# A change to a kernel

A Trainium2 kernel in raw Bass for eight cores. Each change is traced through the code before it is run; then its result is given, and at the end why.

## The inputs

From the reference program:

~~~python
D_MODEL = 1024
BATCH = 8
SEQ = 2048
DEPTH = 2
DEC_BATCH = 128
DEC_SEQ = 8
PAST_LEN = 16384
PAGE_SIZE = 128
MIX = D_MODEL
W_A = MIX // 4
W_B = MIX // 4
W_C = MIX // 4
W_D = MIX - W_A - W_B - W_C
K_A = 3
H_B = 4
DV = W_B // H_B
DK = DV // 2
GATE_RANK = 16
GATE_TAU = 16.0
GLA_CHUNK = 16
K_C = 31
H_D = 4
D_CHUNK = 128
D_FF = 4 * D_MODEL
ALPHA = (2 * DEPTH) ** 0.25
BETA = (8 * DEPTH) ** -0.25
LN_EPS = 1e-5
SEG = (3 * W_A, H_B * DK, H_B * DK, W_B, W_B, GATE_RANK, 2 * W_C, 2 * W_D)
IN_COLS = int(sum(SEG))
SPLIT_AT = tuple(int(s) for s in np.cumsum(SEG)[:-1])
kernel_name = 'hymba_style_conv_gla_conformer_gmlp_step'
def setup_inputs(seed: int = 0) -> dict:
    key = jax.random.key(seed)
    ks = jax.random.split(key, 32)
    def nrm(k, shape, s):
        return jax.random.normal(k, shape, jnp.float32) * s
    return {
        'x_prompt': nrm(ks[0], (BATCH, SEQ, D_MODEL), 1.0),
        'x_sample': nrm(ks[1], (DEC_BATCH, DEC_SEQ, D_MODEL), 1.0),
        'state_conv_a': nrm(ks[2], (DEPTH, DEC_BATCH, K_A - 1, W_A), 1.0),
        'state_gla': nrm(ks[3], (DEPTH, DEC_BATCH, H_B, DK, DV), 0.5),
        'state_conv_c': nrm(ks[4], (DEPTH, DEC_BATCH, K_C - 1, W_C), 0.5),
        'w_in': nrm(ks[5], (DEPTH, D_MODEL, IN_COLS), D_MODEL ** -0.5),
        'a_conv_w': nrm(ks[6], (DEPTH, K_A, W_A), K_A ** -0.5),
        'b_gate_w2': nrm(ks[7], (DEPTH, GATE_RANK, H_B * DK), GATE_RANK ** -0.5),
        'b_gate_b': nrm(ks[8], (DEPTH, H_B * DK), 0.01),
        'b_norm_g': 1.0 + nrm(ks[9], (DEPTH, W_B), 0.01),
        'c_conv_w': nrm(ks[10], (DEPTH, K_C, W_C), K_C ** -0.5),
        'c_conv_b': nrm(ks[11], (DEPTH, W_C), 0.01),
        'c_ln_g': 1.0 + nrm(ks[12], (DEPTH, W_C), 0.01),
        'c_ln_b': nrm(ks[13], (DEPTH, W_C), 0.01),
        'd_ln_g': 1.0 + nrm(ks[14], (DEPTH, W_D), 0.01),
        'd_ln_b': nrm(ks[15], (DEPTH, W_D), 0.01),
        'd_ws': nrm(ks[16], (DEPTH, H_D, D_CHUNK, D_CHUNK), D_CHUNK ** -0.5),
        'd_bs': 1.0 + nrm(ks[17], (DEPTH, H_D, D_CHUNK), 0.01),
        'w_out': nrm(ks[18], (DEPTH, MIX, D_MODEL), BETA * MIX ** -0.5),
        'ln1_g': 1.0 + nrm(ks[19], (DEPTH, D_MODEL), 0.01),
        'ln1_b': nrm(ks[20], (DEPTH, D_MODEL), 0.01),
        'w_ff1': nrm(ks[21], (DEPTH, D_MODEL, D_FF), D_MODEL ** -0.5),
        'w_ff2': nrm(ks[22], (DEPTH, D_FF, D_MODEL), BETA * D_FF ** -0.5),
        'ln2_g': 1.0 + nrm(ks[23], (DEPTH, D_MODEL), 0.01),
        'ln2_b': nrm(ks[24], (DEPTH, D_MODEL), 0.01),
    }
~~~

## The kernel

This version passes the check below. Parts that the changes do not touch are left out, as marked.

~~~python
import os
import numpy as np
import ml_dtypes
from contextlib import ExitStack
import concourse.bass as bass
import concourse.mybir as mybir
from concourse.bass_utils import run_bass_kernel_spmd
F32 = mybir.dt.float32
BF16 = mybir.dt.bfloat16
ALU = mybir.AluOpType
AF = mybir.ActivationFunctionType
AX = mybir.AxisListType
# ... lines 13 to 19 stand in the diff
SMP = 2
MSTART = -0.1
FSTART = 0.0
# ... lines 23 to 29 stand in the diff
def I(name, *a, **k):
    return lambda e: getattr(e, name)(*a, **k)
class Op:
    __slots__ = ("eng", "fns", "reads", "writes", "deps", "signal", "cnt", "dkey", "didx", "cost",
                 "lat", "nbytes", "key", "tab", "seq", "left", "succ", "ready", "order", "edges", "beg", "fin", "alt", "held", "adj")
    def __init__(self, eng, fns, reads, writes, dkey, cost, lat, nbytes, tab):
        self.eng = eng
        self.fns = fns
# ... lines 38 to 43 left out
        self.dkey = dkey
# ... lines 45 to 58 left out
class Prog:
# ... lines 60 to 69 left out
    def add(self, eng, fns, reads=(), writes=(), dkey=None, cost=100.0, lat=60.0, nbytes=0, tab=None):
# ... lines 71 to 74 left out
        if not isinstance(fns, list):
            fns = [fns]
# ... lines 77 to 104 left out
    def pe(self, mms, reads=(), writes=()):
        cost = sum(c for _, c in mms)
        return self.add("pe", [f for f, _ in mms], reads, writes, cost=cost, lat=200.0)
    def act(self, fn, reads=(), writes=(), n=512, tab=None):
        return self.add("act", fn, reads, writes, cost=190.0 + 0.833 * n, lat=60.0, tab=TABLES.get(tab))
    def dve(self, fn, reads=(), writes=(), n=512, rate=1.1):
        return self.add("dve", fn, reads, writes, cost=140.0 + rate * n, lat=60.0)
    def either(self, afn, vfn, reads=(), writes=(), n=512, rate=1.1):
        op = self.act(afn, reads, writes, n)
        op.alt = ("dve", [vfn], 140.0 + rate * n)
        return op
    def pool(self, fn, reads=(), writes=(), n=64):
        return self.add("pool", fn, reads, writes, cost=800.0 + 2.3 * n, lat=60.0)
    def dma(self, q, out, in_, reads=(), writes=(), dkey=None, nbytes=65536, **kw):
        cost = 1300.0 if q == "pool" else 70.0
        return self.add(q, I("dma_start", out=out, in_=in_, **kw), reads, writes, dkey=(q, dkey), cost=cost,
                        lat=3000.0, nbytes=nbytes)
# ... lines 122 to 274 left out
    def emit(self, block):
        emap = {"pe": "tensor", "act": "scalar", "dve": "vector", "pool": "gpsimd", "sp": "sync"}
        prog = self
        def mk(ename):
            def body(eng):
                waited = {}
                for op in prog.ops[ename]:
                    need = {}
                    for d in op.edges:
                        if d.dkey is not None:
                            s = prog.dsem[d.dkey]
                            v = 16 * d.didx
                            k = ("d", d.dkey)
                        else:
                            s = prog.esem[d.eng]
                            v = d.cnt
                            k = ("e", d.eng)
                        if need.get(k, (None, 0))[1] < v:
                            need[k] = (s, v)
                    for k, (s, v) in need.items():
                        if waited.get(k, 0) >= v:
                            continue
                        eng.wait_ge(s, v)
                        waited[k] = v
                    for f in op.fns:
                        ins = f(eng)
                    if op.dkey is not None:
                        ins.then_inc(prog.dsem[op.dkey], 16)
                    elif op.signal:
                        ins.then_inc(prog.esem[ename], 1)
                if ename == "sp":
                    for k, lst in prog.dkeys.items():
                        v = 16 * len(lst)
                        if waited.get(("d", k), 0) < v:
                            eng.wait_ge(prog.dsem[k], v)
            return body
# ... lines 311 to 323 left out
    def k(self, lo=0, hi=None):
        if hi is None:
            hi = self.n
        b0 = self.boff + lo * self.esz
        b1 = self.boff + hi * self.esz
        return [(self.ns, g) for g in range(b0 // GR, (b1 - 1) // GR + 1)]
    def ap(self, off, dims, parts=128, p0=0):
        return bass.AP(self.t, p0 * self.pstride + self.off + off, [[self.pstride, parts]] + [list(d) for d in dims])
    def c(self, c0, n, parts=128, p0=0):
        return self.ap(c0, [[1, n]], parts, p0)
    def sub(self, lo, n):
        return Buf(self.t, self.pstride, self.off + lo, n, self.esz, self.ns, self.boff + lo * self.esz)
def mm(out, lhsT, rhs, n, start, stop, fp32=False, **kw):
    c = max(n, 56) / 2.4 + 2.5
    return (I("matmul", out, lhsT, rhs, start=start, stop=stop, **kw), c * 4 if fp32 else c)
# ... lines 339 to 341 left out
def build_program():
    nc = bass.Bass("TRN2", target_bir_lowering=False)
    def din(name, shape, dt=F32):
        return nc.dram_tensor(name, shape, dt, kind="ExternalInput")
    def dout(name, shape):
        return nc.dram_tensor(name, shape, F32, kind="ExternalOutput")
    def dint(name, shape, dt):
        return nc.dram_tensor(name, shape, dt, kind="Internal")
# ... lines 350 to 359 left out
    gw2_d = din("gw2", [2, 16, 128])
# ... lines 361 to 384 left out
    def DAP(t, off, dims):
        return bass.AP(t, off, [list(d) for d in dims])
    st = ExitStack()
    with st:
        P = Prog(nc)
        def mk(name, n, dt):
            t = st.enter_context(nc.sbuf_tensor("s_" + name, [128, n], dt))
            esz = 4 if dt == F32 else 2
            return Buf(t, n, 0, n, esz, name, 0)
        NTX = 640
        xbMs = [mk("xbM%d" % i, 8 * (512, NTX)[i == SMP % 2], BF16) for i in range(2)]
        xbF = mk("xbF", 8 * NTX, BF16)
        ymixs = [mk("ymix%d" % i, 8 * (512, NTX)[i == SMP % 2], BF16) for i in range(2)]
        hbuf = mk("hbuf", 8 * NTX, BF16)
        accr = [mk("acc%d" % i, 1024, F32) for i in range(6)]
        fring = [mk("fr%d" % i, 4096, BF16) for i in range(3)]
        mring = [mk("mr%d" % i, WCOLS, BF16) for i in range(2)]
        lngs = [mk("lng%d" % i, 2048, F32) for i in range(2)]
# ... lines 403 to 409 stand in the diff
        trilb = mk("trilb", 128, BF16)
        sblkb = mk("sblkb", 128, BF16)
        hm4 = mk("hm4", 4, F32)
        bmk = mk("bmk", 256, BF16)
        rmask = mk("rmask", 256, BF16)
        tokm = mk("tokm", 16, F32)
        cvec = mk("cvec", 2 * NCV, F32)
        ngb = mk("ngb", 2, F32)
        gw2 = mk("gw2", 128, F32)
        dlng = mk("dlng", 2 * 256, F32)
# ... lines 420 to 428 stand in the diff
        scr_t = st.enter_context(nc.sbuf_tensor("scr", [128, SCRB // 2], BF16))
        scr_h = {BF16: scr_t, F32: scr_t.bitcast(F32)}
        class Arena:
# ... lines 432 to 436 left out
            def carve(self, n, dt):
                esz = 4 if dt == F32 else 2
                b0 = (self.top + 63) // 64 * 64
                self.top = b0 + n * esz
                assert self.top <= self.size, ("scratch overflow", self.top)
                return Buf(self.hs[dt], self.size // esz, b0 // esz, n, esz, self.ns, b0)
# ... lines 443 to 449 left out
            def c(self, c0, n, parts=128, p0=0):
                return self.f.c(c0, n, parts, p0)
            def ap(self, off, dims, parts=128, p0=0):
                return self.f.ap(off, dims, parts, p0)
            def k(self, *a):
                return self.key
        banks = [Bank(i) for i in range(8)]
        ctr = {"M": 0, "F": 0, "ev": 0}
        def mbank():
            ctr["M"] += 1
            return banks[ctr["M"] % 4]
# ... lines 461 to 463 left out
        def evac(out_ap, in_ap, reads, writes, n, eng=None):
            P.either(I("activation", out_ap, in_ap, AF.Copy), I("tensor_copy", out_ap, in_ap), reads, writes, n)
        MT = [[(1024, 1552)], [(512, 1024)], [(0, 512)], [(1552, 2064)], [(2064, 2576)]]
        def w_src(l, ti):
            if ti < 5:
                parts, o = [], 0
# ... lines 470 to 485 left out
        def w_load(kind, S, l, ti):
# ... lines 487 to 497 left out
            parts, n = w_src(l, ti)
# ... lines 499 to 517 left out
        def w_next(ti, gate):
            parts, n = w_src(1, ti)
# ... lines 520 to 525 left out
        def cload(buf, src, q="sp", parts=128, dims=None):
            P.dma(q, buf.ap(0, dims if dims else [[1, buf.n]], parts=parts), src, [], buf.k(), dkey=("c", buf.ns))
# ... lines 528 to 530 left out
        for c in range(4):
            P.dma("sp", accr[c].c(0, 1024), DAP(xp_d, c * 128 * 1024, [[1024, 128], [1, 1024]]), [], accr[c].k(),
                  dkey=("acc", c), nbytes=1 << 19)
        def consts():
            cload(cvec, DAP(cvec_d, 0, [[NCV, 128], [128 * NCV, 2], [1, NCV]]), dims=[[NCV, 2], [1, NCV]])
            cload(rmask, rmask_d.ap())
            cload(hm4, hm4_d.ap())
            for l in range(2):
                P.dve(I("tensor_scalar", ngb.c(l, 1), cvec.c(l * NCV + 6, 1), -1.0, None, ALU.mult),
                      cvec.k(), ngb.k(), 1)
            cload(bmk, bm_d.ap(), "pool")
            cload(trilb, tril_d.ap(), "pool")
# ... lines 543 to 551 stand in the diff
            cload(dlng, DAP(dln_d, l * 512, [[0, 128], [1, 512]]))
            cload(dbias, DAP(dbt_d, l * 4 * 128 * 128, [[128, 128], [128 * 128, 4], [1, 128]]), dims=[[128, 4], [1, 128]])
            wst = lngs[1].sub(0, 1024) if l == 0 else Arena(27 * 1024).carve(8 * 128, F32)
            P.dma("sp", wst.ap(0, [[128, 8], [1, 128]]), DAP(dwst_d, l * 8 * 128 * 128, [[128, 128], [128 * 128, 8], [1, 128]]),
# ... lines 556 to 558 left out
        def rsqrt_small(out_ap, var_ap, tmp, n, reads, writes):
            P.dve(I("tensor_scalar", tmp.c(0, n), var_ap, 1.0, EPS, ALU.mult, ALU.add), reads, tmp.k(0, n), n)
# ... lines 561 to 569 left out
        def emit_M(S, l):
            has_s = S == SMP
            last = S == NSB - 1
            xb_i = mcnt[0] % 2
            xbM = xbMs[xb_i]
            ymix = ymixs[xb_i]
            XS = xbM.n // 8
            mcnt[0] += 1
            nP = 512
            NT = nP + (128 if has_s else 0)
            NCH = NT // 128
            TT = [(0, 512, "p")] + ([(512, 128, "s")] if has_s else [])
            cv = lambda col: cvec.c(l * NCV + col, 1)
            def chs(t0, n):
                return range(t0 // 128, (t0 + n) // 128)
            def kx(t0, n):
                return [("xbM", xb_i, c) for c in chs(t0, n)]
            def ky(part, t0, n):
                return [("ym", xb_i, part, c) for c in chs(t0, n)]
            def mm_fm(wb, nco, cc0, ccn, t0, n, pb, k2=()):
                P.pe([mm(pb.c(0, n, parts=ccn), wb.ap(kc * nco + cc0, [[1, ccn]]), xbM.c(kc * XS + t0, n), n,
                         kc == 0, kc == 7) for kc in range(8)], wb.k() + kx(t0, n) + list(k2), pb.k())
# ... lines 592 to 594 left out
            def cview(buf, j, L, H, t0, n, kind, shift=0):
                if kind == "p":
                    return buf.ap(j * L + t0 + shift, [[1, n]])
                return buf.ap(j * L + H + nP + shift, [[H + 8, 16], [1, 8]])
            def kcv(buf, j, L, H, t0, n, kind, lo, hi):
                if kind == "p":
                    return buf.k(j * L + t0 + lo, j * L + t0 + n + hi)
                return buf.k(j * L + H + nP, j * L + H + nP + 16 * (H + 8))
            def tview(buf, base, n, kind):
                if kind == "p":
                    return buf.ap(base, [[1, n]])
                return buf.ap(base, [[8, 16], [1, 8]])
# ... lines 607 to 613 left out
            for c in range(NCH):
                if l == 0 and S == 0:
                    s_ = hbuf.sub(1024 * c, 1024)
                    P.act(I("activation", s_.c(0, 512), acc_of(S, l, c).c(0, 512), AF.Copy), acc_of(S, l, c).k(), s_.k(0, 512), 512)
                    P.dve(I("tensor_copy", s_.c(512, 512), acc_of(S, l, c).c(512, 512)), acc_of(S, l, c).k(), s_.k(512, 1024), 512)
                    sk = s_.k()
                else:
                    s_ = ymix.sub(c * 1024, 1024)
                    sk = sorted({("ym", xb_i, e // XS, e % XS // 128) for e in range(c * 1024, c * 1024 + 1024, 128)})
                    P.dma("sp", s_.c(0, 1024), DAP((xb0_d, xb1_d)[l], gid(S, c) * 128 * 1024, [[1024, 128], [1, 1024]]),
                          [("xb0", S, c // 4)] if l == 0 else [("xb1", gid(S, c))], sk, dkey=("xin", c), nbytes=1 << 18)
                pb = mbank()
                P.pe([tr(pb.b.c(fc * 128, 128), s_.c(fc * 128, 128), identb.c(0, 128), 128) for fc in range(8)],
# ... lines 627 to 633 stand in the diff
            keT = arB.carve(NT, BF16)
            gsb = arB.carve(2 * NT, BF16)
            vtm = arB.carve(NCH * 256, BF16)
            ketm = arB.carve(NCH * 128, BF16)
            elast = arB.carve(32, F32)
# ... lines 639 to 642 left out
            zlr = arB.carve(NT, F32)
# ... lines 644 to 649 left out
            Sbdb = arB.carve(4 * 256, BF16)
            arT = Arena(mT)
            mQ = arB.top
            sq_ = [arB.carve(512, F32) for _ in range(2)]
            arQ = Arena(mQ)
# ... lines 655 to 665 stand in the diff
                      pb.k() + ngb.k(), kt, n, AF.Exp)
                P.act(I("activation", B3.c(t0, n), B3.c(t0, n), AF.Ln, bias=1.0, scale=1.0), kt, kt, n, AF.Ln)
                for c in chs(t0, n):
                    P.dve(I("tensor_tensor_scan", B4.c(c * 128, 128), rmask.c(0 if c < 4 else 128, 128), B3.c(c * 128, 128), 0.0,
                            ALU.mult, ALU.add), rmask.k() + B3.k(c * 128, c * 128 + 128), B4.k(c * 128, c * 128 + 128), 128, 2.1)
                P.act(I("activation", B3.c(t0, n), B4.c(t0, n), AF.Exp, scale=-1.0 / 16.0), k4, kt, n, AF.Exp)
                P.act(I("activation", B4.c(t0, n), B4.c(t0, n), AF.Exp, scale=1.0 / 16.0), k4, k4, n, AF.Exp)
                if kind == "p":
                    P.dve(I("tensor_copy", elast.ap(0, [[1, 4]]), B3.ap(127, [[128, 4]])), kt, elast.k(), 4)
                else:
                    P.dve(I("tensor_copy", elast.ap(8, [[1, 16]]), B3.ap(512 + 7, [[8, 16]])), kt, elast.k(), 16)
            pairs = [(0, 2), (2, 2)] + ([(4, 1)] if has_s else [])
# ... lines 678 to 689 left out
            ar = Arena(16 * 1024 if has_s else 20 * 1024 + 512)
# ... lines 691 to 752 left out
            if has_s or last:
# ... lines 754 to 761 left out
                if has_s:
                    P.dma("sp", DAP(nas_d, l * 32 * 256, [[256, 32], [1, 256]]), stg_a.c(0, 256, parts=32), stg_a.k(), [], dkey="nas")
                else:
                    P.dma("sp", DAP(nap_d, l * 512, [[256, 2], [1, 256]]), stg_a.c(0, 256, parts=2), stg_a.k(), [], dkey="nap")
            for h in range(4):
                P.either(I("activation", keTm.c(h * NT, NT), keT.c(0, NT), AF.Copy, scale=hm4.c(h, 1)),
                         I("tensor_scalar", keTm.c(h * NT, NT), keT.c(0, NT), hm4.c(h, 1), None, ALU.mult),
                         keT.k() + hm4.k(), keTm.k(h * NT, h * NT + NT), NT, 0.4)
            for (t0, n, kind) in TT:
                pb = mbank()
                c0 = t0 // 128
# ... lines 773 to 779 stand in the diff
                     keTm.k() + qeT.k(c * 128, c * 128 + 128), pa.k())
                mk_ = trilb if kind == "p" else sblkb
                t_, a_ = ta_[0], attm[c % 2]
                evac(t_.c(0, 512), pa.c(0, 512), pa.k(), t_.k(), 512)
# ... lines 784 to 786 left out
            def intra(po, o, c, a_):
                return [mm(po.c(o + h * 64, 64), a_.c(h * 128, 128), vtm.c(c * 256 + h * 64, 64), 64, False, h == 3,
                           skip_group_check=True) for h in range(4)]
            def finish(po, c, m, pi):
# ... lines 791 to 793 left out
                P.dve(I("tensor_reduce", ss.c(s0, m * 4), sq.ap(0, [[64, m * 4], [1, 64]]), AX.X, ALU.add),
                      sq.k(0, m * 256), ss.k(), m * 256)
                P.dve(I("tensor_scalar", ss.c(s0, m * 4), ss.c(s0, m * 4), 1.0 / 64.0, EPS, ALU.mult, ALU.add), ss.k(), ss.k(), 8)
# ... lines 797 to 799 left out
                pt = mbank()
                P.pe([tr(pt.b.c((j * m + i) * 128, 128), on.c(i * 256 + j * 128, 128), identb.c(0, 128), 128)
                      for j in range(2) for i in range(m)], on.k(0, m * 256) + identb.k(), pt.k())
                for j in range(2):
                    P.dve(I("scalar_tensor_tensor", ymix.c((2 + j) * XS + c * 128, m * 128), pt.b.c(j * m * 128, m * 128),
# ... lines 805 to 811 stand in the diff
                pd = mbank()
                P.pe([mm(pd.c(0, 256), ketm.c(c * 128, 128), vtm.c(c * 256, 256), 256, True, True)],
                     ketm.k(c * 128, c * 128 + 128) + vtm.k(c * 256, c * 256 + 256), pd.k())
# ... lines 815 to 824 stand in the diff
                P.pe([mm(po.c(o, 256), qeT.c(c * 128, 128), Sbdb.c(c * 256, 256), 256, True, False, skip_group_check=True)]
                     + intra(po, o, c, a_),
                     qeT.k(c * 128, c * 128 + 128) + Sbdb.k(c * 256, c * 256 + 256) + a_.k() + vtm.k(c * 256, c * 256 + 256), po.k())
                if o:
                    finish(po, c - 1, 2, c // 2)
# ... lines 830 to 836 stand in the diff
                S0b = [arT.carve(4 * 256, BF16) for _ in range(2)]
                ketms = [arQ.carve(4 * 128, BF16) for _ in range(2)]
                qeTs = [arQ.carve(4 * 128, BF16) for _ in range(2)]
                reds = arB.carve(2 * 64, F32)
                P.dma("sp", S0c.ap(0, [[64, 16], [1, 64]]), DAP(stg_d, l * 16 * 8192, [[64, 128], [8192, 16], [1, 64]]),
                      [], S0c.k(), dkey="stg", nbytes=1 << 20)
                a_ = scores(c, "s")
                po = mbank()
# ... lines 845 to 855 left out
                for rd in range(8):
# ... lines 857 to 864 left out
                    for h in range(4):
                        P.dve(I("tensor_tensor", reds.ap(0, [[64, 2], [1, 64]], parts=32, p0=32 * h),
                                pd.ap(64 * h, [[256, 2], [1, 64]], parts=32, p0=32 * h),
                                S0c.ap(rd * 128, [[64, 2], [1, 64]], parts=32, p0=32 * h), ALU.add),
                              pd.k() + kr, reds.k(), 128)
                    P.dve(I("tensor_tensor", S0c.ap(rd * 128, [[64, 2], [1, 64]]), reds.ap(0, [[64, 2], [1, 64]]),
                            elast.ap(8 + rd * 2, [[1, 2], [0, 64]]), ALU.mult), reds.k() + elast.k(), kr, 128)
                P.dma("sp", DAP(ngs_d, l * 16 * 8192, [[64, 128], [8192, 16], [1, 64]]), S0c.ap(0, [[64, 16], [1, 64]]),
                      S0c.k(), [], dkey="ngs", nbytes=5 << 20)
# ... lines 874 to 890 stand in the diff
                cv32 = ar.carve(2 * 512, F32)
# ... lines 892 to 904 stand in the diff
                          [], stc_st.k(), dkey="stc", nbytes=480 * 1024)
                    for grp in range(4):
                        for j in range(2):
# ... lines 908 to 915 stand in the diff
                for (t0, n, kind) in TT:
                    for j in range(2):
                        pb = mbank()
                        mm_fm(w4, nco4, j * 128, 128, t0, n, pb)
                        if l == 0 and S < NSB - 1 and j == 0 and kind == "p":
# ... lines 921 to 924 left out
                            P.dma("pool", DAP(xb0_d, (S + 1) * 512 * 1024, [[1024, 512], [1, 1024]]),
                                  DAP(xp_d, (S + 1) * 512 * 1024, [[1024, 512], [1, 1024]]), [g], [("xb0", S + 1, 0)],
                                  dkey=("xb0", S), nbytes=5 << 19)
                            if S + 1 == SMP:
                                P.dma("pool", DAP(xb0_d, 2048 * 1024, [[1024, 128], [1, 1024]]), xs_d.ap(), [g],
                                      [("xb0", S + 1, 1)], dkey=("xb0s", S), nbytes=5 << 17)
                        P.either(I("activation", ca32.c(j * NT + t0, n), pb.c(0, n), AF.Copy, scale=0.5),
                                 I("tensor_scalar", ca32.c(j * NT + t0, n), pb.c(0, n), 0.5, None, ALU.mult), pb.k(),
                                 ca32.k(j * NT + t0, j * NT + t0 + n), n)
                    for j in range(2):
                        pb = mbank()
                        mm_fm(w4, nco4, 256 + j * 128, 128, t0, n, pb)
# ... lines 937 to 944 stand in the diff
                        if kind == "s":
# ... lines 946 to 990 stand in the diff
                        pb = mbank()
                        P.pe([tr(pb.c(0, 128, parts=30), cst.c(j * 158, 30), ident32.c(0, 128), 128, True)], cst.k() + ident32.k(), pb.k())
                        evac(stg_c.c(j * 128, 128, parts=30), pb.c(0, 128, parts=30), pb.k(), stg_c.k(j * 128, j * 128 + 128), 128)
                    P.dma("sp", DAP(ncp_d, l * 30 * 256, [[256, 30], [1, 256]]), stg_c.c(0, 256, parts=30), stg_c.k(), [], dkey="ncp")
                if has_s:
                    for j in range(2):
                        pb = mbank()
                        P.pe([tr(pb.c(0, 128), cst.c(j * 158 + 30, 128), ident32.c(0, 128), 128, True)], cst.k() + ident32.k(), pb.k())
                        evac(stg_c2.c(j * 128, 128), pb.c(0, 128), pb.k(), stg_c2.k(j * 128, j * 128 + 128), 128)
                    for q in range(16):
                        P.dma("sp", DAP(ncs_d, l * 480 * 256 + q * 30 * 256 + 22 * 256, [[256, 8], [1, 256]]),
                              stg_c2.c(0, 256, parts=8, p0=8 * q), stg_c2.k(), [], dkey=("ncs", q))
            def mixer_d():
# ... lines 1004 to 1006 left out
                ar = Arena(16 * 1024 if has_s else 20 * 1024 + 512)
                if S == 0 and l == 0:
                    ar = Arena(0, xbF, "xbFa")
# ... lines 1010 to 1066 left out
        def load_acc(S, l, c):
            if l == 0:
                src = xs_d.ap() if c == 4 else DAP(xp_d, (S * 512 + c * 128) * 1024, [[1024, 128], [1, 1024]])
                rk = []
            else:
                src = DAP(x2_d, gid(S, c) * 128 * 1024, [[1024, 128], [1, 1024]])
# ... lines 1073 to 1076 left out
        def emit_F(S, l, win):
            has_s = S == SMP
            y_i = fcnt[0] % 2
            ymix = ymixs[y_i]
            fcnt[0] += 1
            NT = 512 + (128 if has_s else 0)
            NCH = NT // 128
            TT = [(0, 512)] + ([(512, 128)] if has_s else [])
            TH = [(0, 256), (256, 256)] + ([(512, 128)] if has_s else [])
            def chs(t0, n):
                return range(t0 // 128, (t0 + n) // 128)
            def lnload(which):
                if S == 0:
                    P.dma("sp", lngs[which].c(0, 2048), DAP(lnv_d, (l * 4 + 2 * which) * 1024, [[0, 128], [1, 2048]]), [],
# ... lines 1091 to 1098 stand in the diff
                a = acc_of(S, l, c)
                P.dve(I("tensor_scalar", f.c(12, 1), f.c(0, 1), f.c(1, 1), 1.0 / 1024.0, ALU.add, ALU.mult), f.k(), f.k(), 1)
                P.dve(I("tensor_scalar", f.c(13, 1), f.c(12, 1), f.c(12, 1), EPS, ALU.mult, ALU.subtract), f.k(), f.k(), 1)
                P.dve(I("tensor_scalar", f.c(15, 1), f.c(2, 1), f.c(3, 1), 1.0 / 1024.0, ALU.add, ALU.mult), f.k(), f.k(), 1)
                P.dve(I("tensor_tensor", f.c(13, 1), f.c(15, 1), f.c(13, 1), ALU.subtract), f.k(), f.k(), 1)
                P.pool(I("tensor_tensor", f.c(14, 1), f.c(13, 1), cNH.c(0, 1), ALU.pow), f.k() + cNH.k(), f.k(), 1)
                P.dve(I("scalar_tensor_tensor", a.c(0, 1024), a.c(0, 1024), f.c(12, 1), lng.c(0, 1024), ALU.subtract, ALU.mult),
                      a.k() + f.k() + lng.k(), a.k(), 1024)
                P.dve(I("scalar_tensor_tensor", a.c(0, 1024), a.c(0, 1024), f.c(14, 1), lng.c(1024, 1024), ALU.mult, ALU.add),
# ... lines 1108 to 1128 left out
            for c in range(NCH):
                for ch in range(2):
# ... lines 1131 to 1134 left out
                    P.dve(I("scalar_tensor_tensor", a.c(0, 512), a.c(0, 512), ALPHA, pb.c(0, 512), ALU.mult, ALU.add,
                            accum_out=fst.c(c * 16 + ch, 1)), a.k() + pb.k(), a.k() + fst.k(c * 16, c * 16 + 16), 600)
# ... lines 1137 to 1139 left out
            for half in range(4):
# ... lines 1141 to 1159 left out
                for ch in range(2):
                    w2 = w_load("F", S, l, 7 + half * 4 + 2 + ch)[0]
                    for c in range(NCH):
# ... lines 1163 to 1176 left out
                        else:
                            P.dve(I("scalar_tensor_tensor", a.c(0, 512), a.c(0, 512), 1.0, pb.c(0, 512), ALU.mult, ALU.add,
                                    accum_out=fst.c(c * 16 + ch, 1)), a.k() + pb.k(), a.k() + fst.k(c * 16, c * 16 + 16), 600)
                            sq(c, ch, pb)
                            if ch == 1:
                                ln(c, 1, l == 1)
                                if l == 1:
                                    dst = ys_d.ap() if c == 4 else DAP(yp_d, (S * 512 + c * 128) * 1024, [[1024, 128], [1, 1024]])
# ... lines 1185 to 1191 left out
        for i, (S, l) in enumerate(order):
# ... lines 1193 to 1202 left out
def _consts():
# ... lines 1204 to 1213 left out
    c["tokm"] = (p[:, None] // 8 == np.arange(16)[None, :]).astype(np.float32)
    return c
def _cvec(inp, l):
    def fm(v, nchunk):
        return np.asarray(v, np.float32).reshape(nchunk, 128).T
    cols = []
    aw = np.asarray(inp["a_conv_w"][l], np.float32)
    for j in range(2):
        for k in range(3):
            cols.append(aw[k, j * 128:(j + 1) * 128][:, None])
# ... lines 1224 to 1235 stand in the diff
def _dbt(inp):
    bs = np.asarray(inp["d_bs"], np.float32)
    out = np.zeros((2, 2, 2, 128, 128), np.float32)
    for l in range(2):
        for j in range(2):
            for gg in range(2):
                out[l, 0, j, 64 * gg:64 * gg + 64, :] = bs[l, 2 * j + gg][None, :]
                out[l, 1, j, 64 * gg:64 * gg + 64, :] = np.tile(bs[l, 2 * j + gg, :8], 16)[None, :]
    return np.ascontiguousarray(out.reshape(8, 128, 128))
def _dwst(inp):
    ws = np.asarray(inp["d_ws"], np.float32)
# ... lines 1247 to 1275 left out
def kernel(**inp):
    inp = {k: np.asarray(v) for k, v in inp.items()}
# ... lines 1278 to 1293 left out
    return tuple(np.ascontiguousarray(o, dtype=np.float32) for o in outs)
~~~

## The check

Each version is built for the chip and then run in the instruction-level simulator with its race detector on. The run must end, and the outputs must be finite and agree with the reference within bounds. A version can fail by a data race, a semaphore race, a deadlock, NaN or inf, wrong values, a read of memory that it has not written, or a refusal by the build. The simulator fills memory that was never written with NaN and refuses most reads of bytes that still belong to an earlier tile.

## Change 1, to the kernel above

~~~diff
--- before.py
+++ after.py
@@ -13,7 +13,7 @@
 DEPTH = 2
 ALPHA = float((2 * DEPTH) ** 0.25)
 EPS = 1e-5
-NCV = 77
+NCV = 149
 GR = 64
 ENGS = ("pe", "act", "dve", "pool", "sp")
 NSB = 4
@@ -23,7 +23,7 @@
 FLAST = -0.2
 NBIG = 12
 NCB = 2
-NSR = 3
+NSR = 2
 WCOLS = 4224
 LEAD = {"sp": 45000.0, "pool": 60000.0}
 TABLES = {AF.Exp: {6}, AF.Ln: {6}, AF.Silu: {18}, AF.Tanh: {11, 18}, AF.Gelu_apprx_tanh: {11}}
@@ -403,7 +403,8 @@
         castbs = [mk("castb%d" % i, 1024, BF16) for i in range(NCB)]
         sring = [mk("sring%d" % i, 512, F32) for i in range(NSR)]
         diagA = mk("diagA", 6 * 128, BF16)
-        diagC = mk("diagC", 62 * 128, BF16)
+        diagC = mk("diagC", 64 * 128, BF16)
+        ident2 = mk("ident2", 64, F32)
         ident32 = mk("ident32", 128, F32)
         identb = mk("identb", 128, BF16)
         onesb = mk("onesb", 128, BF16)
@@ -420,9 +421,10 @@
         dbias = mk("dbias", 2 * 2 * 128, F32)
         wsT = mk("wsT", 2 * 4 * 128, BF16)
         stA = mk("stA", 2 * 2 * 2, BF16)
-        stC = mk("stC", 2 * 2 * 30, BF16)
-        Sbd32 = mk("Sbd32", 2 * 256, F32)
+        stC = mk("stC", 2 * 4 * 15, BF16)
+        Sbd32 = mk("Sbd32", 256, F32)
         cNH = mk("cNH", 8, F32)
+        junk = mk("junk", 512, BF16)
         cEPS = mk("cEPS", 1, F32)
         fst = mk("fst", 5 * 16, F32)
         SCRB = 31 * 1024 + 768
@@ -543,9 +545,11 @@
             cload(sblkb, sblk_d.ap(), "pool")
             cload(tokm, tokm_d.ap())
         P.dve(I("memset", cNH.c(0, 8), -0.5), (), cNH.k(), 8)
+        P.dve(I("memset", gw2.c(0, 128), 0.0), (), gw2.k() + [("gwz", 0)], 128)
         P.dve(I("memset", cEPS.c(0, 1), EPS), (), cEPS.k(), 1)
-        P.dve(I("memset", onesb.c(0, 128), 1.0), (), onesb.k(), 128)
-        P.dve(I("memset", Sbd32.c(0, 512), 0.0), (), Sbd32.k(), 512)
+        P.dve([I("memset", onesb.c(64 * a, 64, 64, 64 * q), 1.0 if a == q else 0.0) for a in range(2) for q in range(2)],
+              (), onesb.k(), 400)
+        P.dve(I("tensor_tensor", ident2.c(0, 64), ident32.c(0, 64), ident32.c(64, 64), ALU.add), ident32.k(), ident2.k(), 64)
         P.dve(I("memset", stA.c(0, 8), 0.0), (), stA.k(), 8)
         P.dve(I("memset", stC.c(0, 120), 0.0), (), stC.k(), 120)
         def d_consts(l):
@@ -627,7 +631,9 @@
                      sk + identb.k(), pb.k())
                 evac(xbM.ap(c * 128, [[XS, 8], [1, 128]]), pb.b.ap(0, [[128, 8], [1, 128]]), pb.k(), [("xbM", xb_i, c)], 1024)
             if S == 0:
-                cload(gw2, DAP(gw2_d, l * 16 * 128, [[128, 16], [1, 128]]), parts=16)
+                for q in range(4):
+                    P.dma("sp", gw2.c(0, 128, parts=16, p0=32 * q + 16), DAP(gw2_d, l * 16 * 128, [[128, 16], [1, 128]]),
+                          [("gwz", 0)], gw2.k() if q == 0 else [("gw2q", q)], dkey=("gw2", q))
             w0, nco0, k20 = w_load("M", S, l, 0)
             arB = Arena(0)
             qeT = arB.carve(NT, BF16)
@@ -655,11 +661,12 @@
             on_ = [arB.carve(512, BF16) for _ in range(2)]
             for (t0, n, kind) in TT:
                 pb = mbank()
-                mm_fm(w0, nco0, 512, 16, t0, n, pb, k20)
-                evac(zlr.c(t0, n, parts=16), pb.c(0, n, parts=16), pb.k(), zlr.k(t0, t0 + n), n)
+                P.pe([mm(pb.c(0, n, parts=32, p0=32 * (kc % 4)), w0.ap(kc * nco0 + 496, [[1, 32]]), xbM.c(kc * XS + t0, n), n,
+                         kc < 4, kc >= 4) for kc in range(8)], w0.k() + kx(t0, n) + list(k20), pb.k())
+                evac(zlr.c(t0, n), pb.c(0, n), pb.k(), zlr.k(t0, t0 + n), n)
                 pb = mbank()
-                P.pe([mm(pb.c(0, n), gw2.c(0, 128, parts=16), zlr.c(t0, n, parts=16), n, True, True, True)],
-                     gw2.k() + zlr.k(t0, t0 + n), pb.k())
+                P.pe([mm(pb.c(0, n), gw2.c(0, 128), zlr.c(t0, n), n, True, True, True)],
+                     gw2.k() + [("gw2q", q) for q in range(1, 4)] + zlr.k(t0, t0 + n), pb.k())
                 kt = B3.k(t0, t0 + n)
                 k4 = B4.k(t0, t0 + n)
                 P.act(I("activation", B3.c(t0, n), pb.c(0, n), AF.Exp, bias=ngb.c(l, 1), scale=-1.0),
@@ -773,7 +780,9 @@
                 P.pe([tr(pb.b.c((c - c0) * 128, 128), keT.c(c * 128, 128), identb.c(0, 128), 128) for c in chs(t0, n)],
                      keT.k(t0, t0 + n) + identb.k(), pb.k())
                 evac(ketm.c(c0 * 128, n), pb.b.c(0, n), pb.k(), ketm.k(c0 * 128, c0 * 128 + n), n)
-            P.dve(I("tensor_copy", Sbdb.c(0, 256), Sbd32.c(l * 256, 256)), Sbd32.k(l * 256, l * 256 + 256), Sbdb.k(0, 256), 256)
+            if S == 0:
+                P.dve(I("memset", Sbd32.c(0, 256), 0.0), (), Sbd32.k(), 256)
+            P.dve(I("tensor_copy", Sbdb.c(0, 256), Sbd32.c(0, 256)), Sbd32.k(), Sbdb.k(0, 256), 256)
             def scores(c, kind):
                 pa = mbank()
                 P.pe([mm(pa.c(h * 128, 128), keTm.c(h * NT + c * 128, 128), qeT.c(c * 128, 128), 128, True, True) for h in range(4)],
@@ -805,7 +814,7 @@
                             cv(7 + j), gsb.c(j * NT + c * 128, m * 128), ALU.mult, ALU.mult),
                           pt.k() + cvec.k() + gsb.k(j * NT + c * 128, j * NT + (c + m) * 128),
                           ky(2 + j, c * 128, m * 128), m * 128)
-            kS = Sbd32.k(l * 256, l * 256 + 256)
+            kS = Sbd32.k()
             po = None
             for c in range(4):
                 a_ = scores(c, "p")
@@ -815,10 +824,10 @@
                 t1 = t1_[c % 2]
                 P.dve(I("scalar_tensor_tensor", t1.c(0, 256), pd.c(0, 256), elast.c(c, 1), bmk.c(0, 256),
                         ALU.mult, ALU.mult), pd.k() + elast.k() + bmk.k(), t1.k(), 256)
-                P.dve(I("scalar_tensor_tensor", Sbd32.c(l * 256, 256), Sbd32.c(l * 256, 256), elast.c(c, 1), t1.c(0, 256),
+                P.dve(I("scalar_tensor_tensor", Sbd32.c(0, 256), Sbd32.c(0, 256), elast.c(c, 1), t1.c(0, 256),
                         ALU.mult, ALU.add), kS + elast.k() + t1.k(), kS, 256)
                 if c < 3:
-                    evac(Sbdb.c((c + 1) * 256, 256), Sbd32.c(l * 256, 256), kS, Sbdb.k((c + 1) * 256, (c + 2) * 256), 256)
+                    evac(Sbdb.c((c + 1) * 256, 256), Sbd32.c(0, 256), kS, Sbdb.k((c + 1) * 256, (c + 2) * 256), 256)
                 o = (c % 2) * 256
                 if o == 0:
                     po = mbank()
@@ -830,7 +839,7 @@
             if last:
                 for h in range(4):
                     P.dma("sp", DAP(ngp_d, l * 8192 + h * 2048, [[64, 32], [1, 64]]),
-                          Sbd32.c(l * 256 + h * 64, 64, parts=32, p0=32 * h), kS, [], dkey="ngp")
+                          Sbd32.c(h * 64, 64, parts=32, p0=32 * h), kS, [], dkey="ngp")
             if has_s:
                 c = 4
                 S0c = arB.carve(16 * 64, F32)
@@ -874,17 +883,18 @@
             def mixer_c():
                 w4, nco4, _ = w_load("M", S, l, 3)
                 if S == 0:
-                    for j in range(2):
-                        for (k0, k1) in ((0, 8), (8, 16), (16, 24), (24, 31)):
-                            P.dve(I("tensor_tensor", diagC.ap((j * 31 + k0) * 128, [[128, k1 - k0], [1, 128]]),
-                                    ident32.ap(0, [[0, k1 - k0], [1, 128]]),
-                                    cvec.ap(l * NCV + 9 + j * 31 + k0, [[1, k1 - k0], [0, 128]]), ALU.mult),
-                                  ident32.k() + cvec.k(), diagC.k((j * 31 + k0) * 128, (j * 31 + k1) * 128), (k1 - k0) * 128)
-                LC = 30 + nP + (16 * 38 if has_s else 0)
+                    for g in range(4):
+                        for q in range(2):
+                            P.dve(I("tensor_tensor", diagC.ap(g * 2048 + q * 64, [[128, 16], [1, 64]]),
+                                    ident2.ap(0, [[0, 16], [1, 64]]),
+                                    cvec.ap(l * NCV + 9 + g * 32 + q * 16, [[1, 16], [0, 64]]), ALU.mult),
+                                  ident2.k() + cvec.k(), diagC.k(g * 2048, g * 2048 + 2048), 1024)
+                LC = 15 + nP // 2 + (16 * 19 if has_s else 0)
+                HS = 15 + nP // 2
                 first = S == 0 and l == 0
                 ar = Arena(14 * 1024 if first else 0)
                 ca32 = ar.carve(2 * NT, F32)
-                gCb = ar.carve(2 * LC, BF16)
+                gP = ar.carve(4 * LC, BF16)
                 cst = ar.carve(2 * 158, F32)
                 if not first:
                     sgt2 = [ar.carve(512, F32) for _ in range(2)]
@@ -892,13 +902,15 @@
                 cb16 = ar.carve(2 * 512, BF16)
                 csq = ar.carve(2 * 512, BF16)
                 ar2 = Arena(0, hbuf, "hbuf") if first else ar
-                mean = ar2.carve(512, F32)
-                msq = ar2.carve(512, F32)
-                rstd = ar2.carve(512, F32)
+                mean = ar2.carve(256, F32)
+                msq = ar2.carve(256, F32)
+                rstd = ar2.carve(256, F32)
                 if first:
                     sgt2 = [ar2.carve(512, F32) for _ in range(2)]
-                for j in range(2):
-                    P.dve(I("tensor_copy", gCb.c(j * LC, 30), stC.c((l * 2 + j) * 30, 30)), stC.k(), gCb.k(j * LC, j * LC + 30), 30)
+                for g in range(4):
+                    P.dve(I("tensor_copy", gP.c(g * LC, 15), stC.c((l * 4 + g) * 15, 15)), stC.k(), gP.k(g * LC, g * LC + 15), 15)
+                def kgs(g):
+                    return gP.k(g * LC + HS, g * LC + LC)
                 if has_s:
                     stc_st = cv32
                     P.dma("sp", stc_st.ap(0, [[256, 4], [1, 256]], parts=120), DAP(stc_d, l * 480 * 256, [[256, 120], [120 * 256, 4], [1, 256]]),
@@ -908,8 +920,11 @@
                             pb = mbank()
                             P.pe([tr(pb.c(0, 120), stc_st.ap(grp * 256 + j * 128, [[1, 128]], parts=120), ident32.ap(0, [[1, 120]], parts=120), 120, True)],
                                  stc_st.k(grp * 256, grp * 256 + 256) + ident32.k(), pb.k())
-                            evac(gCb.ap(j * LC + 30 + nP + grp * 4 * 38, [[38, 4], [1, 30]]), pb.ap(0, [[30, 4], [1, 30]]), pb.k(),
-                                 gCb.k(j * LC + 30 + nP, j * LC + 30 + nP + 16 * 38), 120)
+                            for hf in range(2):
+                                for s in range(2):
+                                    g = 2 * j + hf
+                                    evac(gP.ap(g * LC + HS + grp * 4 * 19, [[19, 4], [1, 15]], parts=64, p0=64 * s),
+                                         pb.ap(s, [[30, 4], [2, 15]], parts=64, p0=64 * hf), pb.k(), kgs(g), 60)
                     P.dma("sp", DAP(ncs_d, l * 480 * 256, [[30 * 256, 16], [1, 22 * 256]]),
                           DAP(stc_d, l * 480 * 256 + 8 * 256, [[30 * 256, 16], [1, 22 * 256]]), [], [], dkey="ncs0")
                     stg_c2 = ar.carve(256, F32)
@@ -937,8 +952,20 @@
                         sgt = sgt2[j]
                         P.act(I("activation", sgt.c(0, n), pb.c(0, n), AF.Tanh, scale=0.5), pb.k(), sgt.k(), n, AF.Tanh)
                         kca = ca32.k(j * NT + t0, j * NT + t0 + n)
-                        P.dve(I("scalar_tensor_tensor", cview(gCb, j, LC, 30, t0, n, kind, shift=30), tview(sgt, 0, n, kind), 1.0,
-                                tview(ca32, j * NT + t0, n, kind), ALU.add, ALU.mult), sgt.k() + kca, kcv(gCb, j, LC, 30, t0, n, kind, 30, 30), n)
+                        for hf in range(2):
+                            g = 2 * j + hf
+                            for s in range(2):
+                                if kind == "p":
+                                    o = gP.ap(g * LC + 15, [[1, n // 2]], parts=64, p0=64 * s)
+                                    a = sgt.ap(s, [[2, n // 2]], parts=64, p0=64 * hf)
+                                    b = ca32.ap(j * NT + t0 + s, [[2, n // 2]], parts=64, p0=64 * hf)
+                                    kg = gP.k(g * LC + 15, g * LC + HS)
+                                else:
+                                    o = gP.ap(g * LC + HS + 15, [[19, 16], [1, 4]], parts=64, p0=64 * s)
+                                    a = sgt.ap(s, [[8, 16], [2, 4]], parts=64, p0=64 * hf)
+                                    b = ca32.ap(j * NT + t0 + s, [[8, 16], [2, 4]], parts=64, p0=64 * hf)
+                                    kg = kgs(g)
+                                P.dve(I("scalar_tensor_tensor", o, a, 1.0, b, ALU.add, ALU.mult), sgt.k() + kca, kg, n // 2)
                         if kind == "p" and last:
                             P.dve(I("scalar_tensor_tensor", cst.c(j * 158, 30), sgt.c(482, 30), 1.0, ca32.c(j * NT + 482, 30), ALU.add, ALU.mult),
                                   sgt.k() + kca, cst.k(), 30)
@@ -946,45 +973,68 @@
                             P.dve(I("scalar_tensor_tensor", cst.c(j * 158 + 30, 128), sgt.c(0, 128), 1.0, ca32.c(j * NT + t0, 128), ALU.add, ALU.mult),
                                   sgt.k() + kca, cst.k(), 128)
                 if not last:
-                    for j in range(2):
-                        P.dve(I("tensor_copy", stC.c((l * 2 + j) * 30, 30), gCb.c(j * LC + nP, 30)),
-                              gCb.k(j * LC + nP, j * LC + nP + 30), stC.k(), 30)
+                    for g in range(4):
+                        P.dve(I("tensor_copy", stC.c((l * 4 + g) * 15, 15), gP.c(g * LC + nP // 2, 15)),
+                              gP.k(g * LC + nP // 2, g * LC + HS), stC.k(), 15)
                 for (t0, n, kind) in TT:
+                    h = n // 2
                     for j in range(2):
                         pb = mbank()
-                        P.pe([mm(tview(pb.f, 0, n, kind), diagC.c((j * 31 + k) * 128, 128), cview(gCb, j, LC, 30, t0, n, kind, shift=k),
-                                 n, k == 0, k == 30) for k in range(31)],
-                             diagC.k(j * 31 * 128, (j + 1) * 31 * 128) + kcv(gCb, j, LC, 30, t0, n, kind, 0, 30), pb.k())
-                        P.either(I("activation", cv32.c(j * 512, n), pb.c(0, n), AF.Identity, bias=cv(71 + j), scale=1.0),
-                                 I("tensor_scalar", cv32.c(j * 512, n), pb.c(0, n), cv(71 + j), None, ALU.add),
-                                 pb.k() + cvec.k(), cv32.k(j * 512, j * 512 + n), n)
-                        P.either(I("activation", csq.c(j * 512, n), cv32.c(j * 512, n), AF.Square),
-                                 I("tensor_tensor", csq.c(j * 512, n), cv32.c(j * 512, n), cv32.c(j * 512, n), ALU.mult),
-                                 cv32.k(j * 512, j * 512 + n), csq.k(j * 512, j * 512 + n), n)
-                        P.either(I("activation", cb16.c(j * 512, n), cv32.c(j * 512, n), AF.Copy),
-                                 I("tensor_copy", cb16.c(j * 512, n), cv32.c(j * 512, n)), cv32.k(j * 512, j * 512 + n),
-                                 cb16.k(j * 512, j * 512 + n), n, 0.52)
+                        for hf in range(2):
+                            g = 2 * j + hf
+                            if kind == "p":
+                                kg = gP.k(g * LC, g * LC + HS)
+                                src = lambda d: gP.c(g * LC + d, h)
+                                dst = pb.c(hf * h, h)
+                            else:
+                                kg = kgs(g)
+                                src = lambda d: gP.ap(g * LC + HS + d, [[19, 16], [1, 4]])
+                                dst = pb.ap(hf * h, [[4, 16], [1, 4]])
+                            P.pe([mm(dst, diagC.c(g * 2048 + d * 128, 128), src(d), h, d == 0, d == 15) for d in range(16)],
+                                 diagC.k(g * 2048, g * 2048 + 2048) + kg, pb.k())
+                        c0, c1 = j * n, j * n + n
+                        P.dve(I("tensor_tensor", cv32.ap(c0, [[h, 2], [1, h]]), pb.ap(0, [[h, 2], [1, h]]),
+                                cvec.ap(l * NCV + 137 + 2 * j, [[1, 2], [0, h]]), ALU.add),
+                              pb.k() + cvec.k(), cv32.k(c0, c1), n)
+                        P.either(I("activation", csq.c(c0, n), cv32.c(c0, n), AF.Square),
+                                 I("tensor_tensor", csq.c(c0, n), cv32.c(c0, n), cv32.c(c0, n), ALU.mult),
+                                 cv32.k(c0, c1), csq.k(c0, c1), n)
+                        P.either(I("activation", cb16.c(c0, n), cv32.c(c0, n), AF.Copy),
+                                 I("tensor_copy", cb16.c(c0, n), cv32.c(c0, n)), cv32.k(c0, c1),
+                                 cb16.k(c0, c1), n, 0.52)
                     p1 = mbank()
-                    P.pe([mm(p1.c(0, n), onesb.c(0, 128), cb16.c(j * 512, n), n, j == 0, j == 1) for j in range(2)],
-                         onesb.k() + cb16.k(), p1.k())
-                    p2 = mbank()
-                    P.pe([mm(p2.c(0, n), onesb.c(0, 128), csq.c(j * 512, n), n, j == 0, j == 1) for j in range(2)],
-                         onesb.k() + csq.k(), p2.k())
+                    P.pe([mm(p1.c(0, h), onesb.c(0, 128), cb16.c(g * h, h), h, g == 0, g == 3) for g in range(4)]
+                         + [mm(p1.c(256, h), onesb.c(0, 128), csq.c(g * h, h), h, g == 0, g == 3) for g in range(4)],
+                         onesb.k() + cb16.k() + csq.k(), p1.k())
                     inv = 1.0 / 256.0
-                    P.either(I("activation", mean.c(0, n), p1.c(0, n), AF.Copy, scale=inv),
-                             I("tensor_scalar", mean.c(0, n), p1.c(0, n), inv, None, ALU.mult), p1.k(), mean.k(), n)
-                    P.act(I("activation", msq.c(0, n), p1.c(0, n), AF.Square, scale=inv), p1.k(), msq.k(), n)
-                    P.dve(I("scalar_tensor_tensor", rstd.c(0, n), p2.c(0, n), inv, msq.c(0, n), ALU.mult, ALU.subtract),
-                          p2.k() + msq.k(), rstd.k(), n)
-                    P.act(I("activation", rstd.c(0, n), rstd.c(0, n), AF.Ln, bias=cEPS.c(0, 1), scale=1.0), rstd.k() + cEPS.k(), rstd.k(), n, AF.Ln)
-                    P.act(I("activation", rstd.c(0, n), rstd.c(0, n), AF.Exp, scale=-0.5), rstd.k(), rstd.k(), n, AF.Exp)
+                    P.either(I("activation", mean.c(0, h), p1.c(0, h), AF.Copy, scale=inv),
+                             I("tensor_scalar", mean.c(0, h), p1.c(0, h), inv, None, ALU.mult), p1.k(), mean.k(), h)
+                    P.act(I("activation", msq.c(0, h), p1.c(0, h), AF.Square, scale=inv), p1.k(), msq.k(), h)
+                    P.dve(I("scalar_tensor_tensor", rstd.c(0, h), p1.c(256, h), inv, msq.c(0, h), ALU.mult, ALU.subtract),
+                          p1.k() + msq.k(), rstd.k(), h)
+                    P.act(I("activation", rstd.c(0, h), rstd.c(0, h), AF.Ln, bias=cEPS.c(0, 1), scale=1.0), rstd.k() + cEPS.k(), rstd.k(), h, AF.Ln)
+                    P.act(I("activation", rstd.c(0, h), rstd.c(0, h), AF.Exp, scale=-0.5), rstd.k(), rstd.k(), h, AF.Exp)
                     for j in range(2):
                         tmpn = sgt2[j]
-                        P.dve(I("tensor_tensor", tmpn.c(0, n), cv32.c(j * 512, n), mean.c(0, n), ALU.subtract),
-                              cv32.k(j * 512, j * 512 + n) + mean.k(), tmpn.k(), n)
-                        P.dve(I("tensor_tensor", tmpn.c(0, n), tmpn.c(0, n), rstd.c(0, n), ALU.mult), tmpn.k() + rstd.k(), tmpn.k(), n)
-                        P.act(I("activation", ymix.c((4 + j) * XS + t0, n), tmpn.c(0, n), AF.Silu, bias=cv(75 + j), scale=cv(73 + j)),
-                              tmpn.k() + cvec.k(), ky(4 + j, t0, n), n, AF.Silu)
+                        c0, c1 = j * n, j * n + n
+                        two = [[h, 2], [1, h]]
+                        bc = [[0, 2], [1, h]]
+                        P.dve(I("tensor_tensor", tmpn.ap(0, two), cv32.ap(c0, two), mean.ap(0, bc), ALU.subtract),
+                              cv32.k(c0, c1) + mean.k(), tmpn.k(), n)
+                        P.dve(I("tensor_tensor", tmpn.ap(0, two), tmpn.ap(0, two), rstd.ap(0, bc), ALU.mult), tmpn.k() + rstd.k(), tmpn.k(), n)
+                        for hf in range(2):
+                            g = 2 * j + hf
+                            fns = []
+                            for q in range(2):
+                                if kind == "p":
+                                    o = ymix.ap((4 + j) * XS + t0 + q, [[2, h]], parts=64, p0=64 * hf)
+                                    i_ = tmpn.ap(hf * h, [[1, h]], parts=64, p0=64 * q)
+                                else:
+                                    o = ymix.ap((4 + j) * XS + t0 + q, [[8, 16], [2, 4]], parts=64, p0=64 * hf)
+                                    i_ = tmpn.ap(hf * h, [[4, 16], [1, 4]], parts=64, p0=64 * q)
+                                fns.append(I("activation", o, i_, AF.Silu, bias=cvec.c(l * NCV + 145 + g, 1, 64, 64 * q),
+                                             scale=cvec.c(l * NCV + 141 + g, 1, 64, 64 * q)))
+                            P.act(fns, tmpn.k() + cvec.k(), ky(4 + j, t0, n) if hf else ky(4 + j, t0, n), 2 * h + 228, AF.Silu)
                 if last:
                     stg_c = ar.carve(256, F32)
                     for j in range(2):
@@ -1091,8 +1141,8 @@
                           lngs[which].k(), dkey=("lng", which), nbytes=1 << 20)
             def sq(c, ch, pb):
                 a = acc_of(S, l, c).sub(ch * 512, 512)
-                P.act(I("activation", pb.c(0, 512), a.c(0, 512), AF.Square, accum_out=fst.c(c * 16 + 2 + ch, 1)), a.k(),
-                      fst.k(c * 16, c * 16 + 16) + pb.k(), 700)
+                P.act(I("activation", junk.c(0, 512), a.c(0, 512), AF.Square, accum_out=fst.c(c * 16 + 2 + ch, 1)), a.k(),
+                      fst.k(c * 16, c * 16 + 16) + junk.k(), 700)
             def ln(c, which, last):
                 lng = lngs[which]
                 f = fst.sub(c * 16, 16)
@@ -1224,12 +1274,19 @@
     cols.append(np.asarray(inp["b_gate_b"][l], np.float32)[:, None])
     cols.append(fm(inp["b_norm_g"][l], 2))
     cw = np.asarray(inp["c_conv_w"][l], np.float32)
-    for j in range(2):
-        for k in range(31):
-            cols.append(cw[k, j * 128:(j + 1) * 128][:, None])
-    cols.append(fm(inp["c_conv_b"][l], 2))
-    cols.append(fm(inp["c_ln_g"][l], 2))
-    cols.append(fm(inp["c_ln_b"][l], 2))
+    for g in range(4):
+        w = cw[:, g * 64:(g + 1) * 64]
+        for q in range(2):
+            tap = np.zeros((2, 64, 16), np.float32)
+            for s in range(2):
+                for d in range(16):
+                    k = 2 * d + s - q
+                    if 0 <= k < 31:
+                        tap[s, :, d] = w[k]
+            cols.append(tap.reshape(128, 16))
+    for name in ("c_conv_b", "c_ln_g", "c_ln_b"):
+        v = np.asarray(inp[name][l], np.float32).reshape(4, 64).T
+        cols.append(np.concatenate([v, v], axis=0))
     out = np.concatenate(cols, axis=1)
     assert out.shape == (128, NCV), out.shape
     return out
~~~

### Trace

**Step 1. The diff, hunk by hunk.**
- `NCV` goes from 77 to 149, which alters `cvec` columns. `NSR` goes from 3 to 2, so one `sring` buffer goes.
- `diagC` has 64*128 columns; `ident2` (64 fp32) is new.
- `stC` becomes 2*4*15, `Sbd32` becomes 256, and `junk` (512 bf16) is new.
- `gw2` is memset. `onesb` becomes block diagonal, `ident2` is computed, and the early `Sbd32` memset goes.
- `gw2` is loaded four times, at partitions 32q+16.
- The gate projection becomes four column groups in one bank. The second matmul has K=128.
- `Sbd32` is shared by both layers and cleared at `S == 0`.
- mixer_c: `gCb` becomes `gP`, time-pair packed in four channel groups; conv, statistics and normalisation follow.
- `sq` writes `junk` instead of the PSUM bank.
- `_cvec` is rebuilt.

**Step 2. Space.** Bytes per partition: cvec +576, sring -2048, diagC +512, ident2 +256, Sbd32 -1024, junk +1024, stC 0. The sum is -704. In scratch, `gP` takes 4*271*2 = 2168, as the old 2*542*2 did; with samples 4*575*2 = 4600, as 2*1150*2. `mean`, `msq` and `rstd` shrink. Nothing grows past a limit. The code that indexes `sring` is left out.

**Step 3. gw2: are the zero rows and the loads ordered?** The memset writes `gw2.k() + [("gwz", 0)]`. Each DMA reads `("gwz", 0)`, so all four wait for it. The q=0 DMA writes `gw2.k()`; q=1..3 write `("gw2q", q)`. The matmul reads `gw2.k() + [("gw2q", q) for q in range(1, 4)]`, so it waits for all four. The layer-1 loads write the same keys that layer-0 matmuls read, so they come after those. Each q has its own dkey, hence its own semaphore. The byte ranges, partitions 16-31, 48-63, 80-95 and 112-127, are disjoint.

**Step 4. Gate projection.** Columns 496..527 of the 528-wide weight tile are 16 foreign columns and 16 gate columns. kc=0 goes to partitions 0-31, kc=1 to 32-63, kc=3 to 96-127, and kc=4 back to 0-31 with start False. Does kc=1's start clear the bits of kc=0? The Trainium skill's PSUM page says the zero region is the bank times the quadrants written, and that groups in different quadrants are independent. kc=4 therefore accumulates. Output starts of 0/32/64/96 are allowed column tiles, and different column tiles may share a bank. All 128 rows are written before `evac(zlr.c(t0, n), ...)`. Foreign rows meet zero rows of `gw2`, and gate rows meet the four copies, so the K=128 product sums all eight kc. How the group check sees four interleaved groups is not printed; by quadrant there is nothing to refuse.

**Step 5. Sbd32.** It is cleared at `S == 0` before the copy into `Sbdb`, and all later uses carry `kS = Sbd32.k()`. Is it safe to share it between layers? `diagC` and `gw2` already hold one layer and are reloaded at `S == 0`, and layer 1 reads `x2_d`/`xb1_d` from DRAM, which fits a layer-outer order. The `ngp` DMA reads `kS`, so the next memset waits for it.

**Step 6. Constants.** `ident2[p, c]` is 1 where p mod 64 = c. `ident32` must be loaded above; lines 528-530 are left out, but transposes already need it. The `onesb` memsets write ones where the column half equals the partition half. Together they cover all four quarters. The only printed readers are the mixer_c sums.

**Step 7. Columns of cvec.** 6 + 1 + 2 = 9; taps 4*2*16 = 128 give 137; three blocks of four end at 149. The offsets 137+2j, 141+g and 145+g match, and the assert agrees.

**Step 8. Convolution arithmetic.** `gP` position m, half s holds time 2(m-15)+s. Output u, half q takes sum over d, s of gP[u+d][s] with weight w[2d+s-q]. The time is (2u+q) - 30 + k with k = 2d+s-q, which is the 31-tap causal filter. d=0, s=0, q=1 gives k=-1, zeroed. d=15, s=1, q=0 gives 31, zeroed. The last read is 255+15 = 270, below HS=271. Samples: 15+3 = 18, below 19. `diagC` index g*2048+d*128+q*64 ends at 8191, inside 8192.

**Step 9. Who writes gP before the matmuls read it?** History 0..14 comes from `stC`, zeroed for each layer. 15..270 come from the four stt instructions for (hf, s). Sample history comes from `pb.ap(s, [[30, 4], [2, 15]], parts=64, p0=64 * hf)`, and new samples from [[8,16],[2,4]]. Both halves s are filled, so no stale byte is read. Saving `g * LC + nP // 2`, positions 256..270, gives the last 30 times.

**Step 10. Are the operands legal?** The stt reads `sgt` and `ca32` both at 64*hf, so two SBUF inputs start in one quadrant; only the output starts at 64*s. For the Silu, input, bias and scale all start at 64*q and the output at 64*hf. Transposed-history copies have one PSUM input. PSUM outputs are fp32 matmul results. The two history copies for s=0 and s=1 write `kgs(g)`, the same keys, so they are ordered even on different engines. hf=0 and hf=1 read different quadrants.

**Step 11. Statistics.** `cb16` block g*h equals j*n + hf*h for n=512 and n=128. p1 columns 0..h-1 and 256..256+h-1 fit one bank. The second group's start clears bits only after the first group's four matmuls, and data stays. Could ACT and DVE read p1 together? `rstd` on DVE reads `msq`, so it follows that ACT read. `mean` against `msq` was an either/ACT pair on p1 before; how the scheduler orders bank readers is left out. Whether a `mean` can be issued on ACT after `msq` beside `rstd` is not shown.

**Step 12. Lists and sq.** `P.act(fns, ...)` signals on the last of two activations. The PSUM page calls the ScalarE and VectorE queues strict FIFO, and the two halves write disjoint even and odd columns. The `onesb` list is of the same kind. `junk` is written by ACT alone and never read; the accumulator stays in fp32 `fst`. `g` is now a loop name beside `[g]` in the DMA gate, whose definition lies in lines 921-924, apparently just before its use.

**Step 13. Forecast.** No printed line yields a fault. The riskiest access is the four-quadrant accumulation in one bank, closed by `kc < 4` giving each quadrant its own start. After it come the cross-partition copies, closed by matching input starts. The version is expected to pass, with residual doubt about the group check and p1's readers.

Verdict before the run: it passes the check (chance of passing: 80 in 100).

### Result

The version passed the check. It also gave the right result on a Trainium2 chip.

## Why change 1 passed

A near version failed with a data race:

~~~text
RaceCondition: Single-core race (core 0)
WRITE(s_onesb) without proper synchronization with prior op WRITE(s_onesb) which is DVE instruction #4, but this WRITE is only synchronized with DVE instructions through #0.
Prior Instruction I-13867 : DVE Memset out=[dt.bfloat16@s_onesb_set:[[128, 128], [1, 128]]] mode=Const constant=0 
Current Instruction I-13868 : DVE Memset out=[dt.bfloat16@s_onesb_set:[[128, 64], [1, 64]]] mode=Const constant=16256 
~~~

From that version to this one:

~~~diff
--- before.py
+++ after.py
@@ -548,5 +548,5 @@
         P.dve(I("memset", gw2.c(0, 128), 0.0), (), gw2.k() + [("gwz", 0)], 128)
         P.dve(I("memset", cEPS.c(0, 1), EPS), (), cEPS.k(), 1)
-        P.dve([I("memset", onesb.c(0, 128), 0.0), I("memset", onesb.c(0, 64, 64), 1.0), I("memset", onesb.c(64, 64, 64, 64), 1.0)],
+        P.dve([I("memset", onesb.c(64 * a, 64, 64, 64 * q), 1.0 if a == q else 0.0) for a in range(2) for q in range(2)],
               (), onesb.k(), 400)
         P.dve(I("tensor_tensor", ident2.c(0, 64), ident32.c(0, 64), ident32.c(64, 64), ALU.add), ident32.k(), ident2.k(), 64)
~~~

The place where a near version broke is the block-diagonal `onesb`. The near version issued three memsets in one op: all of `onesb` to 0.0, then two quarters to 1.0. `emit` places waits only before an op's functions (`for f in op.fns: ins = f(eng)`) and attaches `then_inc` to the last one, so no semaphore orders functions of one list among themselves. The message shows exactly that pair: I-13867, `constant=0` over `[[128, 128], [1, 128]]`, and I-13868, `constant=16256` (bf16 1.0) over `[[128, 64], [1, 64]]`, "only synchronized with DVE instructions through #0". Two Vector writes in program order to the same bytes count as a race without a wait or an explicit drain between them.

This version's comprehension writes four disjoint quarters: `64 * a` picks the columns and 64 partitions from `64 * q`, with 1.0 where `a == q`. No byte is written twice, so no order inside the list is needed. Readers depend on the whole op through `onesb.k()`.

The rule comes from the message and `emit`; the Vector page likewise says the DRAIN does not replace a semaphore for a same-engine read after write, but does not speak of two writes. The other new list outside TensorE, the two Silu activations, writes alternate columns (`t0 + q`, step 2), so it too is disjoint. The matmul lists do write the same PSUM bytes again (`kc` and `kc + 4`) and passed; the PSUM page says that TensorE's writes land in issue order.

The trace in hindsight. The forecast was right. Step 6 found that the four memsets "cover all four quarters", and step 12 noted that the Silu list writes disjoint columns and that `onesb` is "of the same kind". That is the deciding property, though the trace never said why a list needs it, and step 13 ranked the four-quadrant accumulation as riskiest instead.

One insufficient reason, though the quotation is true: step 12 says the "PSUM page calls the ScalarE and VectorE queues strict FIFO" as support; the near version shows that queue order alone does not satisfy the detector for overlapping Vector writes. The disjoint columns that the step also names carry its conclusion.

The pass settles for the check the doubts on the group check (step 4) and p1's readers (step 11). Steps 2, 5, 6, 11 and 12 leaned on left-out lines.

To carry over. When one scheduled op issues several VectorE or ScalarE instructions and signals only on the last, check that their outputs share no byte and that none reads another's output; issue order on such an engine does not replace a semaphore.
